# A change to a kernel

A Trainium2 kernel in Tile for eight cores. Each change is traced through the code before it is run; then its result is given, and at the end why.

## The inputs

From the reference program:

~~~python
D_MODEL = 2048
BATCH = 1
SEQ = 256
DEPTH = 2
N_MIXERS = 2
PLE_DIM = 256
D_FF = ((8 * D_MODEL // 3 + 255) // 256) * 256
EPS = 1e-6
GM_WIDTH = D_MODEL
GM_CHUNK = 128
GM_HEAD_DIM = 128
GM_HEADS = GM_WIDTH // GM_HEAD_DIM
S5_WIDTH = D_MODEL
S5_GROUP = 16
S5_GROUPS = S5_WIDTH // S5_GROUP
S5_STATE = 64
DT_MIN = 1e-3
DT_MAX = 1e-1
N_A = (DEPTH + 1) // 2
N_B = DEPTH // 2
kernel_name = "hybrid_gmlp_s5_interleaved_trunk"
~~~

The reference program's inputs, by name, type and shape, before any split over the cores:

~~~text
x: bfloat16 [1, 256, 2048]
p: bfloat16 [2, 1, 256, 256]
norm_mix: bfloat16 [2, 2048]
norm_ffn: bfloat16 [2, 2048]
norm_ple: bfloat16 [2, 2048]
norm_final: bfloat16 [2048]
gm_w_in: bfloat16 [1, 2048, 4096]
gm_ln_g: bfloat16 [1, 2048]
gm_ln_b: bfloat16 [1, 2048]
gm_w_s: bfloat16 [1, 16, 128, 128]
gm_b_s: bfloat16 [1, 16, 128]
gm_w_out: bfloat16 [1, 2048, 2048]
s5_w_in: bfloat16 [1, 2048, 2048]
s5_a_re: bfloat16 [1, 128, 64]
s5_a_im: bfloat16 [1, 128, 64]
s5_log_dt: bfloat16 [1, 128]
s5_b_re: bfloat16 [1, 128, 64, 16]
s5_b_im: bfloat16 [1, 128, 64, 16]
s5_c_re: bfloat16 [1, 128, 16, 64]
s5_c_im: bfloat16 [1, 128, 16, 64]
s5_d: bfloat16 [1, 2048]
s5_w_out: bfloat16 [1, 2048, 4096]
ffn_w1: bfloat16 [2, 2048, 5632]
ffn_w3: bfloat16 [2, 2048, 5632]
ffn_w2: bfloat16 [2, 5632, 2048]
ple_w_gate: bfloat16 [2, 2048, 2048]
ple_w_proj: bfloat16 [2, 256, 2048]
~~~

## The kernel

This version passes the check below. Parts that the changes do not touch are left out, as marked.

~~~python
import math
import concourse.bass as bass
import concourse.tile as tile
from concourse import mybir
BF = mybir.dt.bfloat16
F32 = mybir.dt.float32
HF = mybir.dt.float16
AF = mybir.ActivationFunctionType
OP = mybir.AluOpType
AX = mybir.AxisListType
C8 = ("core_a", "core_b", "hbm")
# ... lines 12 to 18 stand in the diff
UP = 32.0
S_X = (2.0 ** -8, 2.0 ** -12, 2.0 ** -7, 2.0 ** -9, 2.0 ** -13)
GROUPS = [list(range(8))]
def input_shard_spec():
    return {
        "norm_ffn": (None, C8),
        "norm_ple": (None, C8),
        "norm_final": (C8,),
        "gm_ln_g": (None, C8),
        "gm_ln_b": (None, C8),
        "gm_w_s": (None, C8, None, None),
        "gm_b_s": (None, C8, None),
        "gm_w_out": (None, None, C8),
        "s5_w_in": (None, None, C8),
        "s5_a_re": (None, C8, None),
        "s5_a_im": (None, C8, None),
        "s5_log_dt": (None, C8),
        "s5_b_re": (None, C8, None, None),
        "s5_b_im": (None, C8, None, None),
        "s5_c_re": (None, C8, None, None),
        "s5_c_im": (None, C8, None, None),
        "s5_d": (None, C8),
        "ffn_w1": (None, None, C8),
        "ffn_w3": (None, None, C8),
        "ffn_w2": (None, C8, None),
        "ple_w_gate": (None, None, C8),
        "ple_w_proj": (None, None, C8),
    }
class K:
    def __init__(self, tc, ins, out):
        self.tc, self.nc, self.ins, self.out = tc, tc.nc, ins, out
# ... lines 50 to 56 stand in the diff
            n *= s
        acc, prev = n, None
        for q, m in reversed(self.wd):
            acc += m
# ... lines 61 to 67 stand in the diff
                reason="weight pacing")
        self.wd.append((d, n))
        return d
    def mm(self, ps, pairs, start=True, stop=True):
        n = len(pairs)
        for i, (l, r) in enumerate(pairs):
            self.nc.tensor.matmul(ps, l, r, start=start and i == 0, stop=stop and i == n - 1)
    def ts(self, out, in0, s1, op0, s2=None, op1=None, eng=None, **kw):
        e = eng or self.nc.vector
        if op1 is None:
# ... lines 78 to 88 left out
class Plan:
    def __init__(self):
        self.steps, self.by = [], {}
    def add(self, label, fn, pe=0.0, after=(), at=0.0, prio=0):
        assert label not in self.by, label
        st = dict(label=label, fn=fn, pe=pe, after=list(after), at=at, prio=prio, n=len(self.steps))
        self.steps.append(st)
        self.by[label] = st
    def order(self):
        done, todo, free, out = {}, list(self.steps), 0.0, []
        while todo:
            best = None
            for st in todo:
                if any(x not in done for x, _ in st["after"]):
                    continue
                r = max([st["at"]] + [done[x] + d for x, d in st["after"]])
                t = max(r, free) if st["pe"] else r
                key = (t, st["prio"], st["n"])
                if best is None or key < best[0]:
# ... lines 108 to 110 left out
            if st["pe"]:
                free = done[st["label"]]
            out.append((key[0], st))
            todo.remove(st)
        return out
def bc(ap, shape):
    return ap.to_broadcast(list(shape))
def kernel(tc, ins, outs):
    k = K(tc, ins, outs[0])
    PS = bass.MemoryType.PSUM
# ... lines 121 to 140 stand in the diff
    VRc = cst.tile([40, 128], BF, name="VRc")
    LDr = cst.tile([40, 2], BF, name="LDr")
    V.memset(VRc[:], 0.0)
    A.dma_start(out=VRa[:], in_=nm[0].rearrange("(r c) -> r c", c=128))
    A.dma_start(out=VRb[10:12, :], in_=ins["gm_ln_g"][:].rearrange("l (r c) -> (l r) c", c=128))
    A.dma_start(out=VRb[12:14, :], in_=ins["gm_ln_b"][:].rearrange("l (r c) -> (l r) c", c=128))
    A.dma_start(out=VRb[2:6, :], in_=ins["norm_ffn"][:].rearrange("l (r c) -> (l r) c", c=128))
    A.dma_start(out=VRb[6:10, :], in_=ins["norm_ple"][:].rearrange("l (r c) -> (l r) c", c=128))
    gmv = wts.tile([128, 16, 256], BF, name="gmv", tag="w8", bufs=4)
# ... lines 150 to 202 stand in the diff
        for i in range(5):
            w = wts.tile([128, D], BF, name=f"w2_{l}{i}", tag=f"w2_{i}")
            k.wload(w[:], v[128 * i:128 * i + 128, :])
# ... lines 206 to 227 stand in the diff
                    base=0, channel_multiplier=1)
    idb = cst.tile([128, 128], BF, name="idb")
    V.tensor_copy(out=idb[:], in_=idf[:])
    idh = cst.tile([128, 128], HF, name="idh")
    V.tensor_copy(out=idh[:], in_=idf[:])
    oneb = cst.tile([128, 128], BF, name="oneb")
    V.memset(oneb[:], 1.0)
    mhalf = cst.tile([128, 1], F32, name="mhalf")
    V.memset(mhalf[:], -0.5)
    UZ = [actp.tile([128, 2, 4, 4, 32], HF, name=f"uz{h}") for h in range(2)]
    for h in range(2):
        G.memset(UZ[h][:], 0.0)
    VT = cst.tile([128, 16], F32, name="VT")
    VB = cst.tile([128, 14], F32, name="VB")
    VC = cst.tile([128, 40], F32, name="VC")
    VU = cst.tile([128, 8], F32, name="VU")
# ... lines 244 to 247 left out
    def prep_vt():
        ps = psm.tile([128, 16], BF, name=f"p_{k.lbl}", tag="sm")
        T.transpose(ps[:], VRa[:], idb[0:16, 0:16])
        V.tensor_copy(out=VT[:], in_=ps[:])
    def prep_vb():
        ps = psm.tile([128, 14], BF, name=f"p_{k.lbl}", tag="sm")
        T.transpose(ps[:], VRb[:], idb[0:14, 0:14])
# ... lines 255 to 258 left out
    def prep_vc():
        V.tensor_copy(out=VRc[32:40, :].rearrange("r (g p) -> r g p", g=2),
                      in_=bc(LDr[32:40, :].unsqueeze(2), [8, 2, 64]))
        ps = psm.tile([128, 40], BF, name=f"p_{k.lbl}", tag="sm")
        T.transpose(ps[:], VRc[:], idb[0:40, 0:40])
        V.tensor_copy(out=VC[:], in_=ps[:])
    AGT = [[actp.tile([128, 8 * 258], HF, name=f"agb{h}{i}") for i in range(2)] for h in range(2)]
# ... lines 266 to 268 left out
    STB = [[actp.tile([128, 8, 1], F32, name=f"stb{h}{i}") for i in range(5)] for h in range(2)]
    LNB = [actp.tile([128, 8, 2], F32, name=f"lnb{h}") for h in range(2)]
    shared = [t[:] for h in range(2) for t in AGT[h] + [LNB[h]] + STB[h]]
    nsem = 2 * (1 + 7 + 4 + 5 + 1)
    with tc.collective(replica_groups=GROUPS, shared_outs=shared, sems=nsem) as cc:
        sems = list(cc.sems)
        def ag(dst, src, pat="R p a b -> S p R a b", kind="repeat"):
            r = sems.pop(0)
            inc = cc.remote_dma_broadcast_einops(dst, src, remote_sem=r, **{kind: pat})
            cc.wait_inc(r, inc, acquire=[dst])
        hT = [actp.tile([128, 16, 128], HF, name=f"hT{h}", tag=f"hT{h}") for h in range(2)]
# ... lines 280 to 283 left out
        vt, ut = [None, None], [None, None]
        WcT = cst.tile([128, 2, 128], BF, name="WcT")
        Tb = cst.tile([128, 2, 128], F32, name="Tb")
        pT = cst.tile([128, 2, 2, 256], BF, name="pT")
        pp0, pp1, ppg = [None, None], [None, None], [None, None]
        def kslice(buf, i):
            return buf[:, i // 2, i % 2, :]
        def acttile(h):
            return actp.tile([128, 2, 128], F32, name="xr", tag=f"xr{h}", bufs=2)
        def xgtile(h):
            return actp.tile([128, 2, 128], HF, name="xg", tag=f"xg{h}", bufs=2)
        def f1(name):
            return tmp.tile([128, 2, 128], F32, name=name, tag="k1", bufs=7)
        def trans(h, b):
            ps = pf.tile([128, 8, 128], BF, name=f"p_{k.lbl}", tag="f")
            for i in range(8):
                T.transpose(ps[:, i, :], xin[h][:, (8 * b + i) * 128:(8 * b + i + 1) * 128], idb[:])
            k.tt(hT[h][:, 8 * b:8 * b + 8, :], ps[:],
                 bc(VT[:, 8 * b:8 * b + 8].unsqueeze(2), [128, 8, 128]), OP.mult)
        def stat0(h):
            ss = tmp.tile([128, 1], F32, name="ss")
            k.act(AGT[h][1][:, 0:D].bitcast(BF), xin[h][:], AF.Square, accum_out=ss[:])
            k.ts(ss[:], ss[:], 1.0 / D, OP.mult, EPS, OP.add)
            rr = tmp.tile([128, 1], F32, name="rr0")
            k.tt(rr[:], ss[:], mhalf[:], OP.pow, eng=G)
            r0[h] = rr
        def bcast(rr, h):
            ps = psm.tile([128, 128], F32, name=f"p_{k.lbl}", tag="sm")
            T.matmul(ps[:], bc(rr[:], [128, 128]), idf[:], start=True, stop=True)
            rb = tmp.tile([128, 128], F32, name=f"rb{h}")
# ... lines 314 to 317 left out
        def res0(h):
            ps = psm.tile([128, 2, 128], BF, name=f"p_{k.lbl}", tag="sm")
            for j in range(2):
                T.transpose(ps[:, j, :], xown[:, h, 128 * j:128 * j + 128], idb[:])
            xres[h] = acttile(h)
            A.copy(out=xres[h][:], in_=ps[:])
            mk_xpg(h, g_ffn[0])
        def mk_xpg(h, g):
            xpg[h] = tmp.tile([128, 2, 128], F32, name="xpg", tag=f"xpg{h}", bufs=1)
# ... lines 327 to 333 stand in the diff
            sq = tmp.tile([128, 256], F32, name="vsq", tag="k1", bufs=7)
            k.act(v_[:], ps[:], AF.Gelu_apprx_tanh, scale=r0[h][:], accum_out=st[:, 0:1])
            k.act(sq[:], v_[:], AF.Square, accum_out=st[:, 1:2])
            pay = actp.tile([128, 2], F32, name=f"vpay{h}")
            k.ts(pay[:], st[:], 1.0 / D, OP.mult)
# ... lines 339 to 345 stand in the diff
            k.tt(u_[:], ps[:], bc(rb0[h][:].unsqueeze(1), [128, 2, 128]), OP.mult)
            k.act(u_[:], u_[:], AF.Gelu_apprx_tanh)
            ut[h] = u_
        def prep_ws():
            bss = f1("bss")
            k.ts(bss[:], bsb[:], S_UV, OP.mult)
            ps = psm.tile([128, 2, 128], BF, name=f"p_{k.lbl}", tag="sm")
            for j in range(2):
                T.transpose(ps[:, j, :], wsr[:, j, :], idb[:])
# ... lines 355 to 358 left out
        def prep_ws2(bss):
            ps2 = psm.tile([128, 2, 128], F32, name=f"p_{k.lbl}", tag="sm")
# ... lines 361 to 364 left out
        def gm_ln(h):
            ms = tmp.tile([128, 2], F32, name=f"d_{k.lbl}", tag="ms")
            V.tensor_reduce(out=ms[:], in_=LNB[h][:].rearrange("p r c -> p c r"), axis=AX.X, op=OP.add)
            m2 = tmp.tile([128, 1], F32, name="m2")
            k.tt(m2[:], ms[:, 0:1], ms[:, 0:1], OP.mult)
            va = tmp.tile([128, 1], F32, name="va")
            k.stt(va[:], ms[:, 1:2], EPS, m2[:], OP.add, OP.subtract)
            rs = tmp.tile([128, 1], F32, name="rs")
            k.tt(rs[:], va[:], mhalf[:], OP.pow, eng=G)
            vn = tmp.tile([128, 256], HF, name="vn")
            k.ts(vn[:], vt[h][:], ms[:, 0:1], OP.subtract, rs[:], OP.mult)
            vn_[h] = vn
        def gm_mix(h):
            vn = vn_[h]
            ps = psm.tile([128, 2, 128], F32, name=f"p_{k.lbl}", tag="sm")
# ... lines 380 to 388 left out
        def sq_res(h):
            XSQ[h] = tmp.tile([128, 2, 128], BF, name="xsq")
            k.act(XSQ[h][:], xres[h][:], AF.Square)
        def send_stats(h, si):
            ps = psm.tile([128, 1], F32, name=f"p_{k.lbl}", tag="sm")
            k.mm(ps[:], [(XSQ[h][:, j, :], oneb[:, 0:1]) for j in range(2)])
            pay = actp.tile([128, 1], F32, name=f"stp{h}{si}")
            k.ts(pay[:], ps[:], S_X[si] ** 2 / D, OP.mult, EPS / 8 * S_X[si] ** 2, OP.add)
            ag(STB[h][si][:], pay[:], "R p c -> S p R c")
        RR = {}
        def recv_rr(h, si):
            ms = tmp.tile([128, 1], F32, name=f"d_{k.lbl}", tag="msr")
            V.tensor_reduce(out=ms[:], in_=STB[h][si][:].rearrange("p r c -> p c r"), axis=AX.X, op=OP.add)
            rr = tmp.tile([128, 1], F32, name="rrr")
            k.tt(rr[:], ms[:], mhalf[:], OP.pow, eng=G)
            RR[h, si] = rr
# ... lines 405 to 411 stand in the diff
            for j in range(2):
                k.stt(xg[:, j, :], ps[:, j, :], gu_ffn[0][:, j:j + 1], xpg[h][:, j, :], OP.mult, OP.add)
            ag(AGB[h][1], xg[:])
            xn = acttile(h)
            k.stt(xn[:], ps[:], UP, xres[h][:], OP.mult, OP.add)
            xres[h] = xn
            sq_res(h)
            mk_xpg(h, g_ple[0])
        ffb, fps = {}, {}
        def ffn_tiles(l, b):
# ... lines 422 to 431 stand in the diff
                    w = W13[l][kk // 4]
                    T.matmul(ent[0][:, slot, :], w[:, kk % 4, c:c + 128], kslice(buf, kk),
                             start=ent[1], stop=kk == 15, skip_group_check=True)
                    ent[1] = False
        def ffn_act(l, h, b, si):
            ps = fps[l, h, b][0]
            rb = RB[h, si]
            if b == 0:
                ffb[h] = actp.tile([128, 6, 128], HF, name="ff", tag=f"ff{h}")
# ... lines 441 to 450 left out
            regs = [(slice(0, 128), slice(0, n))] + ([(slice(0, 64), slice(1, 2))] if b == 2 else [])
# ... lines 452 to 458 left out
        def ffn_out(l, h, b, abuf):
            j, rs = b // 2, range(4 * (b % 2), 4 * (b % 2) + 4)
            if b == 0:
                asrc[l, h] = actp.tile([128, 2, 8, 128], HF, name="as", tag=f"hT{h}")
            src = asrc[l, h]
            ps = pf.tile([128, 4, 128], F32, name=f"p_{k.lbl}", tag="f")
            first = True
            for kk in range(6):
                for i, r in enumerate(rs):
                    c = 128 * (2 * r + j)
                    T.matmul(ps[:, i, :], W2[l][kk][:, c:c + 128], ffb[h][:, kk, :],
                             start=first, stop=kk == 5, skip_group_check=True)
                    first = False
            dst = src[:, j, rs[0]:rs[0] + 4]
            if b % 2 == 0:
                A.copy(out=dst, in_=ps[:])
            else:
                V.tensor_copy(out=dst, in_=ps[:])
                ag(abuf[:, j], src[:, j], "R p S t -> S p R t", kind="rearrange")
        T3 = {}
        def ffn_red(l, h, j, abuf, gbuf, gnext):
            av = abuf[:, j]
            t1 = tmp.tile([128, 4, 128], HF, name=f"d_{k.lbl}", tag="k1", bufs=7)
            t2 = tmp.tile([128, 2, 128], HF, name="t2", tag="k1", bufs=7)
# ... lines 483 to 489 left out
            if j == 1:
# ... lines 491 to 495 left out
                if gnext is not None:
                    mk_xpg(h, gnext)
        def prep_pT(l):
            ps = psm.tile([128, 2, 256], BF, name=f"p_{k.lbl}", tag="sm")
            for kt in range(2):
                for h in range(2):
                    T.transpose(ps[:, kt, 128 * h:128 * h + 128], praw[:, l, h, 128 * kt:128 * kt + 128], idb[:])
            A.copy(out=pT[:, l], in_=ps[:])
        def prep_pp0(h):
            ps = psm.tile([128, 2, 128], F32, name=f"p_{k.lbl}", tag="sm")
            for j in range(2):
                k.mm(ps[:, j, :], [(wpj[:, 0, kt, 128 * j:128 * j + 128], pT[:, 0, kt, 128 * h:128 * h + 128])
                                   for kt in range(2)])
            t = actp.tile([128, 2, 128], F32, name=f"pp0{h}", tag=f"v{h}")
            A.mul(out=t[:], in_=ps[:], mul=0.5)
            pp0[h] = t
        def prep_pp1(h):
            ps = psm.tile([128, 256], F32, name=f"p_{k.lbl}", tag="sm")
            k.mm(ps[:], [(pT[:, 1, kt, 128 * h:128 * h + 128], wpj[:, 1, kt, :]) for kt in range(2)])
            t = actp.tile([128, 256], F32, name=f"pp1{h}", tag=f"u{h}")
            A.mul(out=t[:], in_=ps[:], mul=0.5)
            pp1[h] = t
        def ple0(h, buf, gbuf, si_in):
            rb = RB[h, si_in]
            ps = PS_[h]
# ... lines 521 to 524 left out
            for j in range(2):
                k.ts(pg[:, j, :], pp0[h][:, j, :], g_mix1[:, j:j + 1], OP.mult)
# ... lines 527 to 530 left out
            t2 = f1("pt2")
            k.stt(t2[:], th[:], 1.0, pp0[h][:], OP.add, OP.mult)
            xn = acttile(h)
            k.tt(xn[:], t2[:], xres[h][:], OP.add)
            xres[h] = xn
            sq_res(h)
            mk_xpg(h, g_ffn[1])
# ... lines 538 to 544 stand in the diff
        def s5_u(h, si):
            rb, ps = RB[h, si], PS_[h]
            u_ = actp.tile([128, 2, 4, 32], HF, name=f"s5u{h}")
            for j in range(2):
                k.tt(u_[:, j].rearrange("p s k -> p k s"),
                     ps[:, j, :].rearrange("p (k s) -> p k s", s=4),
                     rb[:].rearrange("p (k s) -> p k s", s=4), OP.mult)
            for q in range(4):
                r = slice(32 * q, 32 * q + 32)
                if q % 2 == 0:
                    V.tensor_copy(out=UZ[h][r, :, :, q, :], in_=u_[r])
                else:
# ... lines 557 to 563 stand in the diff
                         [(TAB["BT"][:, m, ri, 3 - s, :], UZ[h][:, m, s]) for s in range(4)])
# ... lines 565 to 571 stand in the diff
                for lag in range(4):
                    T.matmul(psY[:, m, lag:4, :].rearrange("p s k -> p (s k)"),
                             TAB["KL"][:, m, lag, :], uf[:, 0:32 * (4 - lag)], start=first, stop=False,
                             skip_group_check=True)
                    first = False
            PY[h] = psY
        def s5_scan(h):
            psB = PB[h]
            cos, sin = TAB["COS"], TAB["SIN"]
            b4 = lambda a: bc(a.unsqueeze(1), [128, 2, 8, 32])
            k2 = lambda n, f=32: tmp.tile([128, 2, 8, f], F32, name=n, tag="k2", bufs=4)
            X1, X2, Dt = k2(f"d_{k.lbl}"), k2("X2"), k2("Dt", 33)
            k.tt(X1[:], psB[:], b4(cos[:, :, 1:33]), OP.mult)
            k.tt(X2[:], psB[:], b4(sin[:, :, 1:33]), OP.mult)
            if h == 0:
                V.memset(Dt[:, :, :, 0:1], 0.0)
            else:
# ... lines 589 to 591 left out
                q = tmp.tile([128, 4, 8, 1], F32, name="cq")
# ... lines 593 to 606 left out
            P1 = tmp.tile([128, 2, 8, 32], HF, name="P1", tag="k1", bufs=7)
            P2 = tmp.tile([128, 2, 8, 32], HF, name="P2", tag="k1", bufs=7)
# ... lines 609 to 611 left out
        def s5_c(h, gbuf):
            P1, P2 = PP[h]
            psY, XC = PY[h], TAB["XC"]
            for m in range(2):
                for s in range(4):
                    for (ty, src, ri) in ((0, P1, 0), (1, P1, 1), (0, P2, 1), (1, P2, 0)):
                        for q in range(4):
                            T.matmul(psY[32 * q:32 * q + 32, m, s, :], XC[:, ty, m, s, 32 * q:32 * q + 32],
# ... lines 620 to 623 left out
            k.act(gt[:].rearrange("p m (k s) -> p m s k", s=4), psY[:], AF.Gelu_apprx_tanh)
            ag(gbuf, gt[:])
        GT = {}
        def s5_gate(h):
            th, t0 = f1("sth"), f1("st0")
            k.act(th[:], PS_[h][:], AF.Tanh, scale=0.5)
            k.ts(t0[:], th[:], 0.5, OP.mult, 0.5, OP.add)
            GT[h] = t0
        def s5_val(h, gbuf):
            g = g_ffn[1]
            t1 = f1("st1")
            k.tt(t1[:], PS_[h][:], GT[h][:], OP.mult)
# ... lines 636 to 645 left out
        def ple1_x(h):
            ps = psm.tile([128, 256], F32, name=f"p_{k.lbl}", tag="sm")
            for j in range(2):
                T.transpose(ps[:, 128 * j:128 * j + 128], xres[h][:, j, :], idf[:])
            X5[h] = tmp.tile([128, 256], F32, name="x5t", tag="k1", bufs=7)
            A.copy(out=X5[h][:], in_=ps[:])
        def ple1(h, buf, si):
# ... lines 653 to 659 stand in the diff
            t1 = k1("lt1")
            k.stt(t1[:], th[:], 1.0, pp1[h][:], OP.add, OP.mult)
            x6 = k1("x6")
            k.tt(x6[:], t1[:], X5[h][:], OP.add)
            pay = actp.tile([128, 258], BF, name=f"fpay{h}")
            sq = k1("lsq")
            ss = tmp.tile([128, 1], F32, name="lss")
            k.act(sq[:], x6[:], AF.Square, accum_out=ss[:])
            k.tt(pay[:, 0:256], x6[:], gfb[:], OP.mult)
            k.ts(pay[:, 256:258].bitcast(F32), ss[:], 1.0 / D, OP.mult, EPS / 8, OP.add)
            ag(FIN[h].bitcast(mybir.dt.uint16), pay[:].bitcast(mybir.dt.uint16), "R p c -> S p R c")
        def final(h):
            ms = tmp.tile([128, 1], F32, name=f"d_{k.lbl}", tag="fms")
            sv_ = FIN[h][:, :, 256:258].bitcast(F32)
            V.tensor_reduce(out=ms[:], in_=sv_.rearrange("p r c -> p c r"), axis=AX.X, op=OP.add)
            rr = tmp.tile([128, 1], F32, name="frr")
            k.tt(rr[:], ms[:], mhalf[:], OP.pow, eng=G)
            o = actp.tile([128, 8, 256], BF, name="o", tag=f"hT{h}")
            for q in range(2):
                k.ts(o[:, 4 * q:4 * q + 4, :], FIN[h][:, 4 * q:4 * q + 4, 0:256], rr[:], OP.mult)
                S.dma_start(out=out[0, 128 * h:128 * h + 128, 1024 * q:1024 * q + 1024],
                            in_=o[:, 4 * q:4 * q + 4, :].rearrange("p r c -> p (r c)"))
        P = Plan()
        M = 0.067
        EX = 4.2
        prev = None
        def seq(label, fn, pe, after, at=0.0, prio=0):
# ... lines 687 to 697 stand in the diff
            seq(f"v{h}", lambda h=h: gm_v(h), 2.3, [(f"tr{h}1", 1.5), (f"st{h}", 0)], 7.0)
            seq(f"rbi{h}", lambda h=h: rb_in(h), 0.1, [(f"v{h}", 0)])
            seq(f"u{h}", lambda h=h: gm_u(h), 2.2, [(f"rbi{h}", 0)], 12.5, 1)
            seq(f"res{h}", lambda h=h: res0(h), 0.2, [(f"u{h}", 0.2)], 13.5, 2)
            seq(f"ln{h}", lambda h=h: gm_ln(h), 0, [(f"v{h}", 3.8), (f"u{h}", 0)])
            seq(f"mix{h}", lambda h=h: gm_mix(h), 0.15, [(f"ln{h}", 1.3), ("ws2", 0.5)])
            seq(f"go{h}", lambda h=h: gm_out(h), 2.2, [(f"mix{h}", 4.0), (f"res{h}", 0)], 17.0)
            si = 0
            L0 = f"go{h}"
            for l in range(2):
# ... lines 708 to 729 stand in the diff
                    ks = range(c1, 16)
# ... lines 731 to 757 stand in the diff
                        [(L0, 4.2), (f"x5{h}", 0), (f"rr{h}{si}", 0)])
                    seq(f"fin{h}", lambda h=h: final(h), 0, [(f"ple1{h}", 5.0)])
                    continue
                seq(f"rb{h}{si}", lambda h=h, si=si: recv_rb(h, si), 0.1, [(f"rr{h}{si}", 0.8)])
                seq(f"pl{h}0", lambda h=h: mm_feat(h, 0, PLE[0], AGB[h][1], "ps_pl"), 16 * M, [(L0, 4.2)])
# ... lines 763 to 769 stand in the diff
                        [(f"ple{h}", 4.6)] if j == 0 else [(f"si{h}0", 0)])
                seq(f"su{h}", lambda h=h: s5_u(h, 2), 0, [(f"si{h}1", 0), (f"rb{h}2", 0)])
                seq(f"sb{h}", lambda h=h: s5_bu(h), 1.1, [(f"su{h}", 1.5), ("prep", 0)])
                seq(f"sk{h}", lambda h=h: s5_kl(h), 0.5, [(f"sb{h}", 0)])
                seq(f"sc{h}", lambda h=h: s5_scan(h), 0, [(f"sb{h}", 0)] + ([("sc0", 0)] if h else []))
                seq(f"sy{h}", lambda h=h: s5_c(h, AGB[h][1]), 2.2, [(f"sc{h}", 5.5), (f"sk{h}", 0)])
                for j in range(2):
                    seq(f"sg{h}{j}", lambda h=h, j=j: mm_feat(h, j, s5o[1], AGB[h][1], "ps_sg"), 16 * M,
                        [(f"sy{h}", 4.0)] if j == 0 else [(f"sg{h}0", 0)])
                seq(f"sga{h}", lambda h=h: s5_gate(h), 0, [(f"sg{h}1", 0)])
                for j in range(2):
                    seq(f"sv{h}{j}", lambda h=h, j=j: mm_feat(h, j, s5o[0], AGB[h][1], "ps_sv2"), 16 * M,
                        [(f"sg{h}1" if j == 0 else f"sv{h}0", 0), (f"sga{h}", 0)])
                seq(f"sva{h}", lambda h=h: s5_val(h, AGB[h][0]), 0, [(f"sv{h}1", 0)])
                L0 = f"sva{h}"
        seq("ws1", lambda: bssbox.append(prep_ws()), 0.2, [("v0", 0)], 10.0, 1)
# ... lines 786 to 795 stand in the diff
            seq(f"prep{i}" if i < NPREP - 1 else "prep", lambda: next(gen, None), PREP_PE.get(i, 0),
                [(last, PREP_GAP)], 0, 4)
            last = f"prep{i}"
        plan = P.order()
        for t, st in plan:
            k.lbl = st["label"]
            print("PLAN %s %.2f %.2f" % (st["label"], t, st["pe"]))
            st["fn"]()
def prep_s5(k, cst, s5p, tmp, psm, par, Braw, Craw, idb, idh, idf, s5d, TAB):
# ... lines 805 to 807 left out
    def t(shape, dt=F32, tag=None, bufs=1):
        n[0] += 1
        return s5p.tile([128] + list(shape), dt, name=f"s5_{n[0]}", tag=tag or f"s5_{n[0]}", bufs=bufs)
    def big(dt=F32):
        return tmp.tile([128, 4, 8, 16], dt, name="s5w", tag="k2", bufs=4)
    LD, AR, AI = par[:, 2], par[:, 0], par[:, 1]
    BX = t([2, 4, 8, 2, 16], HF, tag="big0")
    XC = t([2, 4, 8, 2, 16], HF, tag="big2")
# ... lines 816 to 846 left out
    def reduce2pi(ang, shape):
        q = t(shape, tag="ws", bufs=4)
# ... lines 849 to 860 left out
    ang = t([8, 33], tag="ws", bufs=4)
# ... lines 862 to 919 left out
    for ri, (x, y_, op) in enumerate(((Mr, Mi, OP.subtract), (Mi, Mr, OP.add))):
        s1, s2 = big(), big()
        k.tt(s1[:], bj(Braw[:, 0]), ec(x[:]), OP.mult)
        yield
        k.tt(s2[:], bj(Braw[:, 1]), ec(y_[:]), OP.mult)
        yield
        for g in range(2):
            pp = slice(64 * g, 64 * g + 64)
            k.tt(BX[pp, ri, :, :, g, :], s1[pp], s2[pp], op)
            yield
    V.tensor_reduce(out=fm[:, 0:1], in_=lo[:], axis=AX.X, op=OP.add)
    k.ts(fm[:, 1:2], fm[:, 0:1], -1.0, OP.mult, 1.0, OP.add)
    Cm = t([2, 2, 2, 64], BF)
    for g in range(2):
        A.mul(out=Cm[:, :, :, g, :], in_=Craw[:], mul=fm[:, g:g + 1])
    yield
    psc = psm.tile([128, 2, 2, 128], BF, name=f"p_{k.lbl}", tag="sm")
# ... lines 937 to 948 left out
    for ty, (x, y_) in enumerate(((Lr, Li), (Li, Lr))):
        s1, s2 = big(), big()
# ... lines 951 to 954 left out
        for g in range(2):
            pp = slice(64 * g, 64 * g + 64)
# ... lines 957 to 962 left out
    BXf = BX[:].rearrange("p r j a g c -> p r j a (g c)")
    BT = t([2, 2, 4, 128], HF, tag="big1")
    for m in range(2):
        psb = psm.tile([128, 2, 4, 128], HF, name=f"p_{k.lbl}", tag="sm")
        for ri in range(2):
            for j in range(4):
# ... lines 969 to 975 stand in the diff
            bx = lambda ri: BXf[:, ri, lag, 4 * m:4 * m + 4, :].rearrange("p q f -> p (q f)")
            k.mm(psk[:, lag, :], [(bx(0), CT[:, 0, m, :]), (bx(1), nCi[:, m, :])])
        kf = tmp.tile([128, 4, 4, 32], F32, name="kf", tag="k2", bufs=4)
        k.tt(kf[:], psk[:].rearrange("p l (q f) -> p l q f", q=4),
             bc(qm[:].unsqueeze(1).unsqueeze(3), [128, 4, 4, 32]), OP.mult)
        kv = kf[:].rearrange("p l q f -> p l (q f)")
        k.stt(KL[:, m, 0, :], idf[:], s5d[:, m:m + 1], kv[:, 0], OP.mult, OP.add)
        A.copy(out=KL[:, m, 1:4, :], in_=kv[:, 1:4])
        yield
    TAB.update(BT=BT, KL=KL, COS=COS, SIN=SIN, RT=RT, SN=SN,
               XC=XC[:].rearrange("p y s (m q) g c -> p y m s (q g c)", m=2))
~~~

## The check

Each version is built for the chip and then run in the instruction-level simulator with its race detector on. The run must end, and the outputs must be finite and agree with the reference within bounds. A version can fail by a data race, a semaphore race, a deadlock, NaN or inf, wrong values, a read of memory that it has not written, or a refusal by the build. The simulator fills memory that was never written with NaN and refuses most reads of bytes that still belong to an earlier tile. Tile gives a tile its slot at its first write; tiles of one tag take their slots in the order in which the code first writes them, while other ready work may be reordered; a deadlock over slots is found when the kernel is built. The race detector takes semaphore waits and drains, with what follows from them, as order. Queue order serves between TensorE's matmuls and transposes, except in the row-tile case below; on another engine it does not order a compute instruction's write after an earlier compute instruction's read, whatever the distance. It also counts as data races, when nothing orders them, two engines on one PSUM bank and 32-partition quadrant, reads included; two matmuls from different row tiles of one tiling mode into one bank and quadrant; and two Pool instructions in which different Q7 cores both read or both write the same 16 partitions, the cores being counted from each operand's start partition. A wait on an engine's compute instruction covers its earlier compute instructions. Most reads of SBUF or PSUM bytes last written under another tensor's name are refused, padding included.

## Change 1, to the kernel above

~~~diff
--- before.py
+++ after.py
@@ -12,7 +12,7 @@
 D = 2048
 FF = 704
 EPS = 1e-6
-WINDOW = 1500000
+WINDOW = 1100000
 NPREP, PREP_GAP, PREP_PE = 46, 0.65, {}
 S_UV = 2.0 ** -5
 S_FF = 2.0 ** -6
@@ -50,7 +50,7 @@
         self.wd = []
     def tl(self, pool, shape, dt, name, **kw):
         return pool.tile(list(shape), dt, name=name, **kw)
-    def wload(self, out, in_, hold=None):
+    def wload(self, out, in_, free=False):
         d = self.nc.sync.dma_start(out=out, in_=in_)
         n = 2
         for s in in_.shape:
@@ -61,7 +61,8 @@
             if acc > WINDOW:
                 prev = q
                 break
-        for q in ([prev] if prev is not None else []) + ([hold] if hold is not None else []):
+        if prev is not None and not free:
+            q = prev
             self.tc.add_manual_dep(
                 d.ins, q.ins.name,
                 mybir.DependencyInfo(mybir.DependencyClass.Sync, mybir.DependencyReason.DATA),
@@ -121,20 +122,18 @@
     with tc.tile_pool(name="cst", bufs=1) as cst, tc.tile_pool(name="wts", bufs=1) as wts, \
          tc.tile_pool(name="act", bufs=1) as actp, tc.tile_pool(name="tmp", bufs=2) as tmp, \
          tc.tile_pool(name="s5t", bufs=1) as s5p, \
-         tc.tile_pool(name="pf", bufs=2, space=PS) as pf, \
-         tc.tile_pool(name="pmm", bufs=2, space=PS) as pmm, \
+         tc.tile_pool(name="pf", bufs=6, space=PS) as pf, \
          tc.tile_pool(name="psm", bufs=2, space=PS) as psm, \
-         tc.tile_pool(name="ps5", bufs=2, space=PS) as ps5, \
          tc.manual_schedule():
-        build(k, cst, wts, actp, tmp, s5p, pf, pmm, psm, ps5)
-def build(k, cst, wts, actp, tmp, s5p, pf, pmm, psm, ps5):
+        build(k, cst, wts, actp, tmp, s5p, pf, psm)
+def build(k, cst, wts, actp, tmp, s5p, pf, psm):
     tc, nc, ins, out = k.tc, k.nc, k.ins, k.out
     V, A, G, T, S = nc.vector, nc.scalar, nc.gpsimd, nc.tensor, nc.sync
     X = ins["x"][0]
+    xin = [s5p.tile([128, D], BF, name=f"xin{h}", tag=f"big{h}") for h in range(2)]
+    k.wload(xin[0][:], X[0:128, :])
     pid = nc.sync.partition_id()
     own = lambda n=256, base=0: bass.ds(pid * n + base, n)
-    xin = [s5p.tile([128, D], BF, name=f"xin{h}", tag=f"big{h}") for h in range(2)]
-    S.dma_start(out=xin[0][:], in_=X[0:128, :])
     nm = ins["norm_mix"]
     VRa = cst.tile([16, 128], BF, name="VRa")
     VRb = cst.tile([14, 128], BF, name="VRb")
@@ -150,53 +149,35 @@
     gmu = wts.tile([128, 16, 256], BF, name="gmu", tag="w8", bufs=4)
     gwin = ins["gm_w_in"][0].rearrange("(k p) c -> p k c", p=128)
     for i in range(2):
-        S.dma_start(out=gmv[:, 8 * i:8 * i + 8, :], in_=gwin[:, 8 * i:8 * i + 8, own(256, D)])
-    S.dma_start(out=xin[1][:], in_=X[128:256, :])
-    wsr = cst.tile([128, 2, 128], BF, name="wsr")
-    S.dma_start(out=wsr[:], in_=ins["gm_w_s"][0].rearrange("h t s -> t h s"))
-    bsb = cst.tile([128, 2, 128], BF, name="bsb")
-    S.dma_start(out=VRb[0:2, :], in_=nm[1][own()].rearrange("(r c) -> r c", c=128))
-    S.dma_start(out=bsb[:], in_=ins["gm_b_s"][0].partition_broadcast(128))
-    for i in range(2):
-        S.dma_start(out=gmu[:, 8 * i:8 * i + 8, :], in_=gwin[:, 8 * i:8 * i + 8, own(256, 0)])
-    xown = cst.tile([128, 2, 256], BF, name="xown")
-    S.dma_start(out=xown[:], in_=X.rearrange("(h p) c -> p h c", p=128)[:, :, own()])
+        k.wload(gmv[:, 8 * i:8 * i + 8, :], gwin[:, 8 * i:8 * i + 8, own(256, D)], free=True)
+    k.wload(xin[1][:], X[128:256, :], free=True)
+    wsr = tmp.tile([128, 2, 128], BF, name="wsr", tag="k1", bufs=7)
+    bsb = tmp.tile([128, 2, 128], BF, name="bsb", tag="k1", bufs=7)
+    xown = tmp.tile([128, 2, 256], BF, name="xown", tag="k1", bufs=7)
     gmo = wts.tile([128, 16, 256], BF, name="gmo", tag="w8", bufs=4)
-    v = ins["gm_w_out"][0].rearrange("(k p) c -> p k c", p=128)
-    for i in range(2):
-        k.wload(gmo[:, 8 * i:8 * i + 8, :], v[:, 8 * i:8 * i + 8, :])
-    S.dma_start(out=VRc[0:2, :], in_=ins["s5_d"][:].rearrange("l (r c) -> (l r) c", c=128))
-    S.dma_start(out=VRc[16:24, :], in_=ins["s5_a_re"][0].rearrange("(r g) p -> r (g p)", g=2))
-    S.dma_start(out=VRc[24:32, :], in_=ins["s5_a_im"][0].rearrange("(r g) p -> r (g p)", g=2))
-    S.dma_start(out=LDr[32:40, :], in_=ins["s5_log_dt"][0].rearrange("(r g) -> r g", g=2))
     Braw = s5p.tile([128, 2, 8, 16], BF, name="Braw")
-    S.dma_start(out=Braw[:, 0], in_=ins["s5_b_re"][0].rearrange("(r g) p c -> (g p) r c", g=2))
-    S.dma_start(out=Braw[:, 1], in_=ins["s5_b_im"][0].rearrange("(r g) p c -> (g p) r c", g=2))
     Craw = s5p.tile([128, 2, 2, 64], BF, name="Craw")
-    S.dma_start(out=Craw[:, 0], in_=ins["s5_c_re"][0].rearrange("(m g) c p -> (g c) m p", m=2))
-    S.dma_start(out=Craw[:, 1], in_=ins["s5_c_im"][0].rearrange("(m g) c p -> (g c) m p", m=2))
     praw = cst.tile([128, 2, 2, 256], BF, name="praw", tag="praw")
     wpj = wts.tile([128, 2, 2, 256], BF, name="wpj")
     gfb = cst.tile([128, 256], BF, name="gfb")
-    W13, W2, PLE, s5o, s5i_ = {}, {}, {}, {}, {}
+    W13, W2, PLE, s5o = {}, {}, {}, {}
     w2pad = wts.tile([128, D], BF, name="w2pad")
     G.memset(w2pad[64:128, :], 0.0)
-    def w8(name, view, dst):
-        t = wts.tile([128, 16, 256], BF, name=name, tag="w8", bufs=4)
+    def w8(name, view, cols=slice(0, 256), t=None):
+        t = t or wts.tile([128, 16, 256], BF, name=name, tag="w8", bufs=4)
         for i in range(2):
-            k.wload(t[:, 8 * i:8 * i + 8, :], view[:, 8 * i:8 * i + 8])
+            k.wload(t[:, 8 * i:8 * i + 8, :], view[:, 8 * i:8 * i + 8, cols])
         return t
-    def load_w13(l):
-        W13[l] = []
-        v1 = ins["ffn_w1"][l].rearrange("(k p) c -> p k c", p=128)
-        v3 = ins["ffn_w3"][l].rearrange("(k p) c -> p k c", p=128)
-        for c in range(4):
-            w = wts.tile([128, 4, 2 * FF], BF, name=f"w13_{l}{c}", tag=f"w13_{c}")
-            ks = slice(4 * c, 4 * c + 4)
-            k.wload(w[:, :, 0:FF], v1[:, ks, :])
-            k.wload(w[:, :, 768:768 + 640], v3[:, ks, 0:640])
-            k.wload(w[:, :, FF:768], v3[:, ks, 640:FF])
-            W13[l].append(w)
+    kp = lambda ap: ap.rearrange("(k p) c -> p k c", p=128)
+    def load_w13(l, c):
+        v1, v3 = kp(ins["ffn_w1"][l]), kp(ins["ffn_w3"][l])
+        w = wts.tile([128, 4, 2 * FF], BF, name=f"w13_{l}{c}", tag=f"w13_{c}")
+        W13.setdefault(l, []).append(w)
+        for q in range(2):
+            a, b = slice(2 * q, 2 * q + 2), slice(4 * c + 2 * q, 4 * c + 2 * q + 2)
+            k.wload(w[:, a, 0:FF], v1[:, b, :])
+            k.wload(w[:, a, 768:768 + 640], v3[:, b, 0:640])
+        k.wload(w[:, :, FF:768], v3[:, 4 * c:4 * c + 4, 640:FF])
     def load_w2(l):
         W2[l] = []
         v = ins["ffn_w2"][l]
@@ -206,22 +187,37 @@
             W2[l].append(w)
         k.wload(w2pad[0:64, :], v[640:704, :])
         W2[l].append(w2pad)
-    load_w13(0)
-    S.dma_start(out=praw[:], in_=ins["p"][:].rearrange("l o (h t) c -> t (l o) h c", t=128))
-    S.dma_start(out=wpj[:], in_=ins["ple_w_proj"][:].rearrange("l (t p) c -> p l t c", p=128))
-    S.dma_start(out=gfb[:], in_=ins["norm_final"][0:256].partition_broadcast(128))
+    k.wload(VRb[0:2, :], nm[1][own()].rearrange("(r c) -> r c", c=128))
+    w8("gmu", gwin, own(256, 0), gmu)
+    k.wload(wsr[:], ins["gm_w_s"][0].rearrange("h t s -> t h s"))
+    k.wload(bsb[:], ins["gm_b_s"][0].partition_broadcast(128))
+    k.wload(xown[:], X.rearrange("(h p) c -> p h c", p=128)[:, :, own()])
+    w8("gmo", kp(ins["gm_w_out"][0]), slice(0, 256), gmo)
+    load_w13(0, 0)
+    k.wload(VRc[0:2, :], ins["s5_d"][:].rearrange("l (r c) -> (l r) c", c=128))
+    k.wload(VRc[16:24, :], ins["s5_a_re"][0].rearrange("(r g) p -> r (g p)", g=2))
+    k.wload(VRc[24:32, :], ins["s5_a_im"][0].rearrange("(r g) p -> r (g p)", g=2))
+    k.wload(LDr[32:40, :], ins["s5_log_dt"][0].rearrange("(r g) -> r g", g=2))
+    load_w13(0, 1)
+    load_w13(0, 2)
+    k.wload(Braw[:, 0], ins["s5_b_re"][0].rearrange("(r g) p c -> (g p) r c", g=2))
+    k.wload(Braw[:, 1], ins["s5_b_im"][0].rearrange("(r g) p c -> (g p) r c", g=2))
+    k.wload(Craw[:, 0], ins["s5_c_re"][0].rearrange("(m g) c p -> (g c) m p", m=2))
+    k.wload(Craw[:, 1], ins["s5_c_im"][0].rearrange("(m g) c p -> (g c) m p", m=2))
+    load_w13(0, 3)
     load_w2(0)
-    PLE[0] = w8("ple0", ins["ple_w_gate"][0].rearrange("(k p) c -> p k c", p=128), None)
-    s5i = w8("s5i", ins["s5_w_in"][0].rearrange("(k p) c -> p k c", p=128), None)
-    v = ins["s5_w_out"][0].rearrange("(k p) c -> p k c", p=128)
+    k.wload(praw[:], ins["p"][:].rearrange("l o (h t) c -> t (l o) h c", t=128))
+    k.wload(wpj[:], ins["ple_w_proj"][:].rearrange("l (t p) c -> p l t c", p=128))
+    k.wload(gfb[:], ins["norm_final"][0:256].partition_broadcast(128))
+    PLE[0] = w8("ple0", kp(ins["ple_w_gate"][0]))
+    s5i = w8("s5i", kp(ins["s5_w_in"][0]))
     for s in (1, 0):
-        s5o[s] = wts.tile([128, 16, 256], BF, name=f"s5o{s}", tag="w8", bufs=4)
-        for i in range(2):
-            k.wload(s5o[s][:, 8 * i:8 * i + 8, :], v[:, 8 * i:8 * i + 8, own(256, D * s)])
+        s5o[s] = w8(f"s5o{s}", kp(ins["s5_w_out"][0]), own(256, D * s))
     def late_loads():
-        load_w13(1)
+        for c in range(4):
+            load_w13(1, c)
         load_w2(1)
-        PLE[1] = w8("ple1", ins["ple_w_gate"][1].rearrange("(k p) c -> p k c", p=128), None)
+        PLE[1] = w8("ple1", kp(ins["ple_w_gate"][1]))
     idf = cst.tile([128, 128], F32, name="idf")
     G.memset(idf[:], 1.0)
     G.affine_select(out=idf[:], in_=idf[:], pattern=[[-1, 128]], compare_op=OP.is_equal, fill=0.0,
@@ -327,7 +323,7 @@
             for j in range(2):
                 k.ts(xpg[h][:, j, :], xres[h][:, j, :], g[:, j:j + 1], OP.mult)
         def gm_v(h):
-            ps = pmm.tile([128, 256], F32, name=f"p_{k.lbl}", tag="mm")
+            ps = pf.tile([128, 256], F32, name=f"p_{k.lbl}", tag="f")
             k.mm(ps[:], [(hT[h][:, i, :], gmv[:, i, :]) for i in range(16)])
             v_ = actp.tile([128, 256], F32, name=f"v{h}", tag=f"v{h}")
             st = tmp.tile([128, 2], F32, name="vst")
@@ -339,7 +335,7 @@
             vt[h] = v_
             ag(LNB[h][:], pay[:], "R p c -> S p R c")
         def gm_u(h):
-            ps = pmm.tile([128, 2, 128], F32, name=f"p_{k.lbl}", tag="mm")
+            ps = pf.tile([128, 2, 128], F32, name=f"p_{k.lbl}", tag="f")
             for j in range(2):
                 k.mm(ps[:, j, :], [(gmu[:, i, 128 * j:128 * j + 128], hT[h][:, i, :]) for i in range(16)])
             u_ = actp.tile([128, 2, 128], F32, name=f"u{h}", tag=f"u{h}")
@@ -405,7 +401,7 @@
         def recv_rb(h, si):
             RB[h, si] = bcast(RR[h, si], h)
         def gm_out(h):
-            ps = pmm.tile([128, 2, 128], F32, name=f"p_{k.lbl}", tag="mm")
+            ps = pf.tile([128, 2, 128], F32, name=f"p_{k.lbl}", tag="f")
             for j in range(2):
                 k.mm(ps[:, j, :], [(gmo[:, i, 128 * j:128 * j + 128], kslice(AGB[h][0], i)) for i in range(16)])
             xg = xgtile(h)
@@ -422,10 +418,9 @@
             if b < 2:
                 return [(2 * ii + s, 768 * s + 128 * (2 * b + ii)) for ii in range(2) for s in range(2)]
             return [(0, 512), (1, 768 + 512), (2, 640)]
-        def ffn_mm(l, h, b, tiles, ks, buf, pools):
+        def ffn_mm(l, h, b, tiles, ks, buf):
             if (l, h, b) not in fps:
-                pool, tag = pools[b]
-                fps[l, h, b] = [pool.tile([128, 4, 128], F32, name=f"p_{k.lbl}", tag=tag), True]
+                fps[l, h, b] = [pf.tile([128, 4, 128], F32, name=f"p_{k.lbl}", tag="f"), True]
             ent = fps[l, h, b]
             for slot, c in tiles:
                 for kk in ks:
@@ -538,7 +533,7 @@
         PS_ = {}
         def mm_feat(h, j, w, buf, name):
             if j == 0:
-                PS_[h] = pmm.tile([128, 2, 128], F32, name=f"p_{k.lbl}", tag="mm")
+                PS_[h] = pf.tile([128, 2, 128], F32, name=f"p_{k.lbl}", tag="f")
             k.mm(PS_[h][:, j, :], [(w[:, i, 128 * j:128 * j + 128], kslice(buf, i)) for i in range(16)])
         TAB = {}
         Zt, US, PB, PY, PP = [None, None], {}, {}, {}, {}
@@ -557,7 +552,7 @@
                     A.copy(out=UZ[h][r, :, :, q, :], in_=u_[r])
             US[h] = u_
         def s5_bu(h):
-            psB = ps5.tile([128, 2, 8, 32], F32, name=f"p_{k.lbl}", tag="s5")
+            psB = pf.tile([128, 2, 8, 32], F32, name=f"p_{k.lbl}", tag="f")
             for m in range(2):
                 for ri in range(2):
                     k.mm(psB[:, ri, 4 * m:4 * m + 4, :],
@@ -565,7 +560,7 @@
             PB[h] = psB
         def s5_kl(h):
             u_ = US[h]
-            psY = ps5.tile([128, 2, 4, 32], F32, name=f"p_{k.lbl}", tag="s5")
+            psY = pf.tile([128, 2, 4, 32], F32, name=f"p_{k.lbl}", tag="f")
             first = True
             for m in range(2):
                 uf = u_[:, m].rearrange("p s k -> p (s k)")
@@ -653,7 +648,7 @@
             k1 = lambda n: tmp.tile([128, 256], F32, name=n, tag="k1", bufs=7)
             rh = tmp.tile([128, 1], F32, name="rh")
             k.ts(rh[:], RR[h, si][:], 0.5, OP.mult)
-            ps = pmm.tile([128, 256], F32, name=f"p_{k.lbl}", tag="mm")
+            ps = pf.tile([128, 256], F32, name=f"p_{k.lbl}", tag="f")
             k.mm(ps[:], [(kslice(buf, i), PLE[1][:, i, :]) for i in range(16)])
             th = k1("lth")
             k.act(th[:], ps[:], AF.Tanh, scale=rh[:])
@@ -687,11 +682,11 @@
             P.add(label, fn, pe, after, at, prio)
         gen = prep_s5(k, cst, s5p, tmp, psm, par, Braw, Craw, idb, idh, idf, s5d, TAB)
         bssbox = []
-        seq("vt", prep_vt, 0.1, [], 3.4)
-        seq("vb", prep_vb, 0.1, [("tr01", 0)], 7.0)
+        seq("vt", prep_vt, 0.1, [], 2.4)
+        seq("vb", prep_vb, 0.1, [("u0", 0)], 9.0)
         seq("vc", prep_vc, 0.1, [("u1", 0)], 17.0)
         for h in range(2):
-            at = 4.0 if h == 0 else 9.0
+            at = 3.6 if h == 0 else 8.5
             for b in range(2):
                 seq(f"tr{h}{b}", lambda h=h, b=b: trans(h, b), 0.85, [("vt", 0)] + ([(f"tr{h}0", 0)] if b else []), at)
             seq(f"st{h}", lambda h=h: stat0(h), 0, [(f"tr{h}0", 0)])
@@ -708,22 +703,19 @@
                 buf_in, abuf, gbuf = (AGB[h][1], A2B[h][0], AGB[h][1]) if l == 0 else (AGB[h][0], A2B[h][1], AGB[h][0])
                 si = 0 if l == 0 else 3
                 seq(f"ss{h}{si}", lambda h=h, si=si: send_stats(h, si), 0.1, [(L0, 1.4)])
-                seq(f"rr{h}{si}", lambda h=h, si=si: recv_rr(h, si), 0, [(f"ss{h}{si}", 3.6)])
+                seq(f"rr{h}{si}", lambda h=h, si=si: recv_rr(h, si), 0, [(f"ss{h}{si}", 2.6)])
                 seq(f"rb{h}{si}", lambda h=h, si=si: recv_rb(h, si), 0.1, [(f"rr{h}{si}", 0.8)])
-                c1 = 12 if (l == 0 and h == 0) else 0
-                pools = [(pf, "f"), (pf, "f"), (pmm, "mm") if c1 else (pf, "f")]
+                c1 = 12 if l == 0 else 0
                 pr = [(L0, EX)]
-                if l == 0 and h == 1:
-                    pr.append(("w2_003", 0))
                 if l == 1 and h == 1:
                     pr.append(("w2_103", 0))
                 last = None
                 for c in range(c1 // 4):
                     for b in range(3):
                         lab = f"f{l}{h}c{c}{b}"
-                        seq(lab, lambda l=l, h=h, b=b, c=c, buf=buf_in, pools=pools:
-                            ffn_mm(l, h, b, ffn_tiles(l, b), range(4 * c, 4 * c + 4), buf, pools),
-                            M * 4 * (4 if b < 2 else 3), pr if last is None else [(last, 0)], 20.0 + 4.5 * c)
+                        seq(lab, lambda l=l, h=h, b=b, c=c, buf=buf_in:
+                            ffn_mm(l, h, b, ffn_tiles(l, b), range(4 * c, 4 * c + 4), buf),
+                            M * 4 * (4 if b < 2 else 3), pr if last is None else [(last, 0)], 21.0 + 5.5 * c, h)
                         last = lab
                 for b in range(3):
                     tl = ffn_tiles(l, b)
@@ -731,27 +723,27 @@
                     groups = [tl] if c1 else [[t] for t in tl]
                     for gi, tg in enumerate(groups):
                         lab = f"f{l}{h}{b}{gi}"
-                        seq(lab, lambda l=l, h=h, b=b, tg=tg, ks=ks, buf=buf_in, pools=pools:
-                            ffn_mm(l, h, b, tg, ks, buf, pools),
-                            M * len(tg) * len(ks), pr if last is None else [(last, 0)], 33.0 if c1 else 0)
+                        seq(lab, lambda l=l, h=h, b=b, tg=tg, ks=ks, buf=buf_in:
+                            ffn_mm(l, h, b, tg, ks, buf),
+                            M * len(tg) * len(ks), pr if last is None else [(last, 0)], 37.0 if c1 else 0, h)
                         last = lab
                     seq(f"fa{l}{h}{b}", lambda l=l, h=h, b=b, si=si: ffn_act(l, h, b, si), 0,
                         [(last, 0), (f"rb{h}{si}", 0)])
                 for b in range(4):
                     lab = f"w2_{l}{h}{b}"
                     seq(lab, lambda l=l, h=h, b=b, abuf=abuf: ffn_out(l, h, b, abuf), 24 * M,
-                        [(last, 1.6 if b == 0 else 0), (f"fa{l}{h}2", 0)])
+                        [(last, 1.6 if b == 0 else 0), (f"fa{l}{h}2", 0)], 46.5 if l == 0 else 0, h)
                     last = lab
                 if l == 0 and h == 1:
                     P.add("late", late_loads, 0, [(last, 0)])
                 for j in range(2):
                     seq(f"red{l}{h}{j}", lambda l=l, h=h, j=j, abuf=abuf, gbuf=gbuf:
                         ffn_red(l, h, j, abuf, gbuf, g_mix1 if l == 0 else None), 0,
-                        [(f"w2_{l}{h}{2 * j + 1}", 3.6)] + ([(f"red{l}{h}0", 0)] if j else []))
+                        [(f"w2_{l}{h}{2 * j + 1}", 3.2)] + ([(f"red{l}{h}0", 0)] if j else []))
                 L0 = f"red{l}{h}1"
                 si += 1
                 seq(f"ss{h}{si}", lambda h=h, si=si: send_stats(h, si), 0.1, [(L0, 2.2)])
-                seq(f"rr{h}{si}", lambda h=h, si=si: recv_rr(h, si), 0, [(f"ss{h}{si}", 3.0)])
+                seq(f"rr{h}{si}", lambda h=h, si=si: recv_rr(h, si), 0, [(f"ss{h}{si}", 2.6)])
                 if l == 1:
                     seq(f"x5{h}", lambda h=h: ple1_x(h), 0.4, [(f"ss{h}{si}", 0)])
                     seq(f"ple1{h}", lambda h=h, si=si, gbuf=gbuf: ple1(h, gbuf, si), 2.2,
@@ -763,7 +755,7 @@
                 seq(f"pl{h}1", lambda h=h: mm_feat(h, 1, PLE[0], AGB[h][1], "ps_pl"), 16 * M, [(f"pl{h}0", 0)])
                 seq(f"ple{h}", lambda h=h: ple0(h, None, AGB[h][0], 1), 0, [(f"pl{h}1", 0), (f"rb{h}1", 0), (f"pp0{h}", 0)])
                 seq(f"ss{h}2", lambda h=h: send_stats(h, 2), 0.1, [(f"ple{h}", 2.6)])
-                seq(f"rr{h}2", lambda h=h: recv_rr(h, 2), 0, [(f"ss{h}2", 3.0)])
+                seq(f"rr{h}2", lambda h=h: recv_rr(h, 2), 0, [(f"ss{h}2", 2.6)])
                 seq(f"rb{h}2", lambda h=h: recv_rb(h, 2), 0.1, [(f"rr{h}2", 0.8)])
                 for j in range(2):
                     seq(f"si{h}{j}", lambda h=h, j=j: mm_feat(h, j, s5i, AGB[h][0], "ps_si"), 16 * M,
@@ -786,10 +778,10 @@
         seq("ws2", lambda: prep_ws2(bssbox[0]), 0.1, [("ws1", 1.5)], 0, 1)
         last = "vc"
         for l in range(2):
-            seq(f"pT{l}", lambda l=l: prep_pT(l), 0.4, [("mix1", 0)], 36.0 + l, 3)
+            seq(f"pT{l}", lambda l=l: prep_pT(l), 0.4, [("mix1", 0)], 51.0 + l)
         for h in range(2):
-            seq(f"pp0{h}", lambda h=h: prep_pp0(h), 0.3, [("pT0", 0.6)], 0, 3)
-            seq(f"pp1{h}", lambda h=h: prep_pp1(h), 0.3, [("pT1", 0.6)], 0, 3)
+            seq(f"pp0{h}", lambda h=h: prep_pp0(h), 0.3, [("pT0", 0.6)])
+            seq(f"pp1{h}", lambda h=h: prep_pp1(h), 0.3, [("pT1", 0.6)])
         seq("prep0", lambda: next(gen), 0, [("vc", 0.5), ("mix1", 0.5)])
         last = "prep0"
         for i in range(1, NPREP):
@@ -969,7 +961,7 @@
                 T.transpose(psb[:, ri, j, :], BXf[:, ri, j, 4 * m:4 * m + 4, :].rearrange("p q f -> p (q f)"), idh[:])
         A.copy(out=BT[:, m], in_=psb[:])
         yield
-    KL = cst.tile([128, 2, 4, 128], HF, name="KL", tag="praw")
+    KL = cst.tile([128, 2, 4, 128], HF, name="KL")
     for m in range(2):
         psk = psm.tile([128, 4, 128], F32, name=f"p_{k.lbl}", tag="sm")
         for lag in range(4):
~~~

### Trace

1. The hunks in order.
 - `WINDOW` goes to 1100000. `wload` loses `hold` and gains `free`.
 - The pools `pf` 2, `pmm` 2, `ps5` 2, `psm` 2 become `pf` 6 and `psm` 2.
 - All input loads on Sync go through `k.wload`, reordered. `wsr`, `bsb`, `xown` move from `cst` into tag `k1` (7 slots).
 - `w8` takes columns and an optional tile. `load_w13` works per chunk.
 - `gm_v`, `gm_u`, `gm_out`, `ffn_mm`, `mm_feat`, `s5_bu`, `s5_kl`, `ple1` allocate from `pf`, tag `f`.
 - Plan times and dependencies change: `vb` now after `u0`, `c1 = 12` for both halves at l=0, the `w2_003` dependency gone, `pT` at 51.
 - `KL` leaves tag `praw`.

2. PSUM space. The largest `f` tile is [128, 8, 128] BF or [128, 4, 128] F32, 2048 bytes, one bank. Six plus two is eight banks, as 2+2+2+2 was. Two live tiles never share a bank, so no new engine pair meets in one.

3. SBUF space. `cst` loses 512 + 512 + 1024 bytes (`wsr`, `bsb`, `xown`) and gains `KL`, 2·4·128·2 = 2048 bytes. The net is zero. In `k1` the slot is already 1024 bytes (`f1` is 2·128·4), and `xown` is 2·256·2 = 1024. It fits.

4. Does `wload` itself still work? On the first call `self.wd` is empty, `prev` stays None, and no edge is made. Later edges go from a new DMA to an older one on the same queue, so no cycle can come from them. No printed caller passes `hold`. `in_.shape` of an `own` slice was already used by the old `s5o` loads. The free loads are still appended to `wd`.

5. Are all weight bytes still written? `load_w13(0, c)` with q=0 writes chunks 0:2 from 4c..4c+1, and q=1 writes 2:4 from 4c+2..4c+3, columns 0:704 and 768:1408. Then `w[:, :, FF:768]` takes the last 64 columns of w3. `W13.setdefault(l, []).append(w)` is called with c = 0, 1, 2, 3 in order, so `W13[l][kk // 4]` is right. `w8` with `gmu` writes halves 0:8 and 8:16 from `own(256, 0)`; `gmo` and `s5o` follow the same form. `t = t or wts.tile(...)` rests on a tile object being truthy; nothing printed shows otherwise.

6. Can the Sync queue block itself? Tag `w8` is first written in the order gmv, gmu, gmo, ple0, s5i, s5o1, s5o0, ple1. The first of these to need a release is s5i (gmv, after `v1`). Everything before it, `praw`, `wpj`, `gfb` included, is issued earlier, and gm work needs nothing behind s5i. It does not block.

7. Does moving `vb` make a read come before VB is written? Columns of VB hold the gm LN vectors, and `prep_ws2` or `gm_mix` may use them; those lines are left out. Taking done as start plus `pe` (the line is left out):
 - vt 2.4; tr00 3.6–4.45; tr01 to 5.3; v0 7.0–9.3; rbi0 to 9.4.
 - tr10 to 10.25; tr11 to 11.1; ws1 to 11.3; u0 12.5–14.7.
 - At 14.7 `vb` (prio 0, n=1), `ln0`, `v1` (prio 0), `ws2` (prio 1, ready 12.8) are candidates. `vb` has the lowest n and goes first. `res0` is ready at 14.9, prio 2.

 So VB is written before ws2, res0 and mix0. Only ws1 at 11.1 precedes it; the shown part of ws1 reads `bsb` and `wsr`, no VB.

8. Tag `k1` with three early tenants. Continuing: v1 14.8–17.1, rbi1, u1 17.2–19.4, vc, ws2 19.5, res0 19.6, res1 19.8–20.0, mix0 20.1. Before res1 the printed `k1` tiles are wsr, bsb, xown, vsq0, bss, vsq1: six of seven. `wsr` and `bsb` end at ws1, `xown` at res1. Left-out tiles of ws1 and ws2 would still find those two freed slots.

9. Now the `f` tag, where deadlock is most plausible. go0 24.25–26.45, go1 26.45–28.65. `f00c00` waits go0+4.2 = 30.65. Three steps take 2.95 per chunk; with prio 0 against 1, h=0 runs c0, c1, c2 and its last part (from 37) through to about 42.4. go1 lies before any of them, so no gm tile asks while all are open.

10. h=1 then opens three tiles at 42.4 and reaches `f01c11`, ending near 47.5. At that point `w2_000` (at 46.5, prio 0) overtakes. Open: f010, f011, f012, all with matmuls still later on TensorE. The tiles of f000..f002 are read by `fa000`..`fa002`, planned by 42.4, before w2. w2_000, w2_001, w2_002 take those three slots. Which slot does w2_003 take? By strict rotation it would be f010's, which could not be freed, since f01's remaining matmuls are queued behind: a deadlock. But Tile allocates from a free pool, so any released slot serves, and w2_000's is released by `A.copy(out=dst, in_=ps[:])`, which waits for nothing further on TensorE. Three held plus three turning is enough.

11. Later, pl00 comes in near 61.4 while f01 may still hold three: 3+1. Then w2_01 runs with f01 freed by its `fa`. The S5 part's own open tiles are psB and psY per half plus one PS_ each. `su` reads si's PS_ before `sb`, and `sc` frees psB. At l=1, f10's three may stand beside psY1, psB1 and a PS_ of h=1, up to five or six. The f10 tiles are freed by `fa10b`, whose `rb` needs only `psm`. Nothing there needs a seventh tile held.

12. `PS_[h]` is overwritten at j == 0. The `sv` steps depend on `sga`, `si` on `ple`, `sg` on `sy`, so each reader is traced before the rebinding.

13. `pT` at 51 precedes `pp0` and `pp1` by explicit edges. `ple0` has `pp0{h}` as a dependency; `ple1` has no edge to `pp1`, but `pp1` is ready by about 56, long before `ple1`. `praw` no longer shares a slot with `KL`, so late `pT` reads and early `KL` writes touch separate bytes. Under the old shared tag that order would have mattered.

14. `psm` keeps two slots and takes no new kind of tile. Whether prep holds one across a yield lies partly in left-out lines. Accumulation within f01: `ent[1]` starts the bank once, and the interrupting w2 matmuls write other banks, so the written-bits of f01's bank survive.

15. Remote buffers. The ag calls keep one semaphore each, and the per-half order is unchanged: AGB[h][1] is rewritten by `red` only after every core's w2 payload, which follows its ffn reads. The shorter 2.6 and 3.2 delays alter only plan position, not waits.

16. Weighing. No certain fault was found. The riskiest new access is w2_003's slot while f010..f012 are open; it is closed by `A.copy(out=dst, in_=ps[:])` freeing w2_000's slot in a free pool. The leftover risk is a slot deadlock in `f` or `psm` if allocation or the plan differs from this count. The forecast is a pass.

Verdict before the run: it passes the check (chance of passing: 75 in 100).

### Result

The version passed the check.

## Why change 1 passed

A near version deadlocked:

~~~text
concourse.bass_interp.DeadlockException: Deadlock detected!
Tile KL_1041 (needed by I-1054, InstTensorCopy from kernel.py::975) is waiting for a slot of tag 'praw' of pool 'cst' (bufs=1); all of that tag's slots are held by praw_143.
Tile w13_11_1547 (needed by I-1548, InstDMACopy from kernel.py::54) is waiting for a slot of tag 'w13_1' of pool 'wts' (bufs=1); all of that tag's slots are held by w13_01_166.
Tile p_w2_003_1178 (needed by I-1179, InstMatmult from kernel.py::464) is waiting for a slot of tag 'f' of pool 'pf' (bufs=6); all of that tag's slots are held by p_f01c00_986, p_f01c01_1024, p_f01c02_1055, p_w2_000_1098, p_w2_001_1124, p_w2_002_1152.
[cut]
~~~

From that version to this one:

~~~diff
--- before.py
+++ after.py
@@ -152,7 +152,7 @@
         k.wload(gmv[:, 8 * i:8 * i + 8, :], gwin[:, 8 * i:8 * i + 8, own(256, D)], free=True)
     k.wload(xin[1][:], X[128:256, :], free=True)
-    wsr = cst.tile([128, 2, 128], BF, name="wsr")
-    bsb = cst.tile([128, 2, 128], BF, name="bsb")
-    xown = cst.tile([128, 2, 256], BF, name="xown")
+    wsr = tmp.tile([128, 2, 128], BF, name="wsr", tag="k1", bufs=7)
+    bsb = tmp.tile([128, 2, 128], BF, name="bsb", tag="k1", bufs=7)
+    xown = tmp.tile([128, 2, 256], BF, name="xown", tag="k1", bufs=7)
     gmo = wts.tile([128, 16, 256], BF, name="gmo", tag="w8", bufs=4)
     Braw = s5p.tile([128, 2, 8, 16], BF, name="Braw")
@@ -779,8 +779,8 @@
         last = "vc"
         for l in range(2):
-            seq(f"pT{l}", lambda l=l: prep_pT(l), 0.4, [("mix1", 0)], 36.0 + l, 3)
+            seq(f"pT{l}", lambda l=l: prep_pT(l), 0.4, [("mix1", 0)], 51.0 + l)
         for h in range(2):
-            seq(f"pp0{h}", lambda h=h: prep_pp0(h), 0.3, [("pT0", 0.6)], 0, 3)
-            seq(f"pp1{h}", lambda h=h: prep_pp1(h), 0.3, [("pT1", 0.6)], 0, 3)
+            seq(f"pp0{h}", lambda h=h: prep_pp0(h), 0.3, [("pT0", 0.6)])
+            seq(f"pp1{h}", lambda h=h: prep_pp1(h), 0.3, [("pT1", 0.6)])
         seq("prep0", lambda: next(gen), 0, [("vc", 0.5), ("mix1", 0.5)])
         last = "prep0"
@@ -962,5 +962,5 @@
         A.copy(out=BT[:, m], in_=psb[:])
         yield
-    KL = cst.tile([128, 2, 4, 128], HF, name="KL", tag="praw")
+    KL = cst.tile([128, 2, 4, 128], HF, name="KL")
     for m in range(2):
         psk = psm.tile([128, 4, 128], F32, name=f"p_{k.lbl}", tag="sm")
~~~

The change could most easily have broken in the six `f` slots when `w2_003` asks for one. `f01c00`, `f01c01` and `f01c02` hold three that later matmuls still need. `w2_000` to `w2_002` hold the rest, so one must be emptied first. `w2_000` and `w2_002` are emptied by `A.copy(out=dst, in_=ps[:])` on ScalarE and `w2_001` by `V.tensor_copy(out=dst, in_=ps[:])` on VectorE, so these copies must not all stand behind something that waits for later TensorE work.

The near version broke this. `KL` had `tag="praw"` with one slot, and its message shows the `KL` copy waiting while `praw_143` holds it. The copy reported is `A.copy(out=KL[:, m, 1:4, :], in_=kv[:, 1:4])`, on ScalarE. `praw` is freed only by the transposes of `prep_pT`. With `prio` 3 from 36.0 they lose to busy matmul steps of lower `prio`, while `prep` steps, planned with no `pe`, run on time.

The likely cycle is: `KL` copy, `pT` transposes, `w2_003` matmul ahead of them, `f` slot, `w2_000` copy behind the `KL` copy. The copy of `w2_001` gives no way out: the `k.stt` that writes `KL[:, m, 0, :]`, likely on VectorE (its helper is left out), needs the same slot and stands ahead of it. The `w13_11` wait is a likely consequence.

Here `KL = cst.tile([128, 2, 4, 128], HF, name="KL")` has its own slot, which cuts the cycle. `pT` at 51.0 and 52.0 with default `prio` likely also stops starving. The rule is from the message and the code.

On a chip. No chip run of this version is shown, and a pass in the simulator leaves that open.

The trace in hindsight. The forecast was right. Step 13 decided it: `KL` no longer shares with `praw`, and "Under the old shared tag that order would have mattered". Step 10 recounted the open tiles correctly, as the message lists three of `f01` and `w2_000` to `w2_002`. Its "Three held plus three turning is enough" is false: the near version has the same three and three and jams, so the slot also needs ScalarE's queue clear ahead of `w2_000`'s copy, or VectorE's ahead of `w2_001`'s. Step 16 repeats this. Neither step joined the two tags. Steps 9 and 10 also left out `rb00` and `rb10`, 0.1 each: with them `f01c10` ends after 46.5, so `w2_000` likely overtakes before `f01c11`, with the same three tiles open.

Steps 9 and 10 rest on the left-out finish-time line, steps 7, 8 and 14 partly on left-out bodies. Step 11's count of later `f` holders was a guess. The pass settles those slot doubts for the simulator build. In the starting kernel, `pT` likely came before `KL` in the plan; not run.

To carry over. When a plan reorders steps and a one-slot tag has two tenants, check that the last reader of the first is issued before the write of the second. Then follow what that blocked engine queue must still empty, PSUM slots included.
